# A change to a kernel

A Trainium2 kernel in raw Bass. Each change is traced through the code before it is run; then its result is given, and at the end why.

## The inputs

From the reference program:

~~~python
D_MODEL = 1024
BATCH = 1
SEQ = 256
DEPTH = 2
GRID_W = 64
MEM_LEN = 256
HEAD_DIM = 64
DA_HEADS = 4
DA_VDIM = 2 * HEAD_DIM
DA_QK = DA_HEADS * 2 * HEAD_DIM
DA_V = DA_HEADS * DA_VDIM
Q_BLOCK = 128
NA_HEADS = 8
NA_W = NA_HEADS * HEAD_DIM
NA_WIN_ROWS = 8
NA_WIN_COLS = 16
NA_QCOLS = 16
NA_KCOLS = 32
SC_W = 512
SC_K = 3
N_BRANCH = 3
BRANCH_W = 512
IN_SPLITS = (DA_QK, DA_QK, DA_V, NA_W, NA_W, NA_W, SC_W, SC_W, SC_W, N_BRANCH * D_MODEL)
IN_COLS = 7680
XA_HEADS = 4
XA_DIM = D_MODEL // XA_HEADS
D_FF = 2816
FFN_K = 3
ROPE_THETA = 10000.0
LN_EPS = 1e-5
DEPTH_2 = 1
N_MEM = 256
MAX_POS_OFFSET = 1024
BLOCK = 128
RMS_EPS = 1e-6
NEG_INF = -1e30
MLA_HEADS = 8
MLA_NOPE = 64
MLA_ROPE = 32
MLA_V = 64
MLA_QK_DIM = MLA_NOPE + MLA_ROPE
MLA_Q_RANK = 384
MLA_KV_RANK = 256
MLA_WIDTH = MLA_HEADS * MLA_V
DIL_PAIRS = ((128, 1), (512, 4), (2048, 16))
DIL_GROUPS = 3
DIL_HEADS_PER_GROUP = 4
DIL_HEADS = DIL_GROUPS * DIL_HEADS_PER_GROUP
DIL_HEAD_DIM = 128
MEM_HEADS = 4
def setup_inputs(seed=0):
    out = dict(first_inputs(seed))
    for name, value in second_inputs(seed + 1).items():
        if name != "x":
            out[name + "_2"] = value
    return out
def setup_inputs(seed=0):
    import zlib
    import numpy as np
    out = dict(_drawn_inputs(seed))
    spreads = {}
    factors = {'lam_q1': 4.107,
     'lam_q2': 3.223,
     'lam_k2': 4.772,
     'subln_g': 8.0,
     'rpb': 23.43,
     'ffn_conv_b': 8.0,
     'mla_q_norm_2': 9.408,
     'g_mem_2': 3.516,
     'conv_b_2': 6.963,
     'mla_kv_norm_2': 2.877}
    for name, (base, spread) in spreads.items():
        noise = np.random.default_rng([zlib.crc32(name.encode()), seed]).standard_normal(out[name].shape)
        drawn = base * np.exp(spread * noise) if base else spread * noise
        out[name] = __import__('jax').numpy.asarray(drawn.astype(out[name].dtype))
    for name, factor in factors.items():
        out[name] = (out[name] * factor).astype(out[name].dtype)
    return out
~~~

## The kernel

This version passes the check below. Parts that the changes do not touch are left out, as marked.

~~~python
from contextlib import ExitStack
import numpy as np
import concourse.bass as bass
from concourse import mybir
F32 = mybir.dt.float32
F32R = mybir.dt.float32r
I32 = mybir.dt.int32
ACT = mybir.ActivationFunctionType
ALU = mybir.AluOpType
AX = mybir.AxisListType
P = 128
T = 256
D = 1024
DC = D // P
# ... lines 15 to 33 left out
RPB_H, RPB_R, RPB_C = 8, 15, 31
NJ = 6
def columns(*parts):
    at, n = {}, 0
    for name, width in parts:
        at[name] = n
        n += width
    return at, n
CONST, CONST_N = columns(("ident", P), ("inv", 1), ("eps_ln", 1), ("eps_rms", 1), ("emb_g", DC), ("emb_b", DC),
                         ("rot1", P), ("cos", 2 * T), ("sin", 2 * T), ("ones", P), ("na_mask", 64),
                         ("causal", 384), ("rot2", 96))
CONST_FIRST = CONST["rot1"]
COL1, COL1_N = columns(("ln_g", 3 * DC), ("ln_b", 3 * DC), ("subln", 1), ("one_minus", 1), ("lam_init", 1),
                       ("sc_w", 12), ("ffn_w", 3 * FC), ("ffn_b", FC), ("lam", 256))
COL2, COL2_N = columns(("g_mem", DC), ("g_pre_mix", DC), ("q_norm", 3), ("kv_norm", 2), ("b_gate", 24),
                       ("g_pre_ffn", DC), ("conv_w", 6 * FC), ("conv_b", 2 * FC))
COL_N = max(COL1_N, COL2_N)
SLOPES = np.exp2(-8.0 * np.arange(1, 13, dtype=np.float64) / 12).astype(np.float32).reshape(4, 3).T
COUNTS = {
    "general_full0": (2, 26, 27),
    "general_full1": (2, 26, 26),
    "general_full2": (2, 25, 26),
    "general_full3": (2, 25, 26),
    "weights_half_used": (0, 92, 87),
    "scores_full": (0, 20, 24),
    "probsT_full": (0, 16, 24),
    "attn_out_full": (0, 12, 12),
    "down_full": (0, 4, 4),
    "std_ready": (1, 3, 8),
    "xhat_tile1_ready": (1, 3, 4),
    "general_free0": (2, 26, 27),
    "general_free2": (2, 25, 26),
    "weights_hi_done": (4, 178, 165),
    "xT_gained": (4, 12, 12),
    "general_free1": (2, 26, 26),
    "general_free3": (2, 25, 26),
    "lam_exp": (0, 1, 0),
    "exp_done": (0, 20, 16),
    "probsT_ready": (0, 16, 24),
    "attn_out_read": (0, 12, 12),
    "ya_sq": (0, 1, 0),
    "attn_out_hi": (0, 8, 8),
    "memT_hi_ready": (0, 2, 0),
    "conv_init": (0, 11, 22),
    "silu_done": (0, 11, 11),
    "squares_done": (0, 0, 8),
    "cT_hi_ready": (0, 0, 3),
# ... lines 81 to 87 stand in the diff
    "weights_lo_done": (4, 178, 165),
    "lam_sums": (0, 1, 0),
    "rope_ready": (0, 4, 5),
    "neg_max_ready": (0, 20, 16),
    "probs_ready": (0, 16, 16),
    "yc_ready": (0, 4, 0),
    "scores_read": (0, 8, 20),
    "ya_ready": (0, 4, 0),
    "merge_step": (0, 12, 12),
    "merged_ready": (0, 4, 4),
    "memT_lo_ready": (0, 2, 0),
    "ffn_act_ready": (0, 11, 11),
    "angle_ready": (0, 0, 1),
    "ya_lo_ready": (0, 0, 1),
    "square_sums_ready": (0, 0, 1),
    "z_tile0_added": (0, 0, 1),
    "z_ready": (0, 0, 1),
# ... lines 105 to 111 stand in the diff
    "bias_in": (0, 1, 0),
    "bias_ready": (0, 1, 0),
    "mem2_in": (0, 0, 1),
    "pos_in": (0, 0, 1),
    "dil_in": (0, 0, 1),
    "x_in": (1, 0, 0),
    "const_in": (1, 0, 0),
    "mem_in": (1, 0, 0),
    "weights_landed0": (1, 36, 33),
    "weights_landed1": (1, 36, 33),
    "weights_landed2": (1, 36, 33),
    "weights_landed3": (1, 35, 33),
    "weights_landed4": (1, 35, 32),
    "tables_in": (1, 0, 0),
    "out_done": (0, 0, 2),
}
class Signal:
    def __init__(self, name, sem, unit, stage):
        self.name, self.sem, self.unit, self.stage = name, sem, unit, stage
        self.pro, self.per, self.post = COUNTS.get(name, (0, 0, 0))
    def at(self, n):
        return self.sem, self.unit * (self.stage.base(self) + n + 1)
    def last(self):
        return self.at(self.stage.said[self.name] - 1)
    def more(self):
        self.stage.count(self)
        return self.sem, self.unit
class Stage:
    def __init__(self):
        self.kind, self.layer, self.said, self.seen = "pro", 0, {}, {}
    def enter(self, kind, layer=0):
        self.kind, self.layer, self.said = kind, layer, {}
    def base(self, s):
        if self.kind == "pro":
            return 0
        if self.kind == "layer":
            return s.pro + self.layer * s.per
        return s.pro + DEPTH * s.per
    def count(self, s, k=1):
        self.said[s.name] = self.said.get(s.name, 0) + k
        which = ("pro", "layer", "post").index(self.kind)
        self.seen.setdefault(s.name, [0, 0, 0])[which] += k
def jobs_of(kind):
    sets = {"layer": (("da", 8), ("na", 8), ("xa", 4)), "post": (("mla", 8), ("dil", 4), ("mem", 4))}[kind]
    return [(name, i) for name, n in sets for i in range(n)]
def parts_of(name):
    return 3 if name == "dil" else 1
def build(nc, a, out):
    stage = Stage()
    ctx = ExitStack()
    with ctx:
        def signal(name, unit=1):
            return Signal(name, ctx.enter_context(nc.semaphore(name)), unit, stage)
        sizes = (("raw", RAW * HALF_N), ("w_hi", SPLIT * HALF_N), ("w_lo", SPLIT * HALF_N), ("x", 2 * D), ("z", 2 * D),
                 ("xT_hi", 2 * D), ("xT_lo", 2 * D), ("memT", 2 * D), ("big", 24 * T), ("y", 12 * T),
# ... lines 167 to 180 left out
        x_tok = sb("x_tok", 2 * D, "x")
        z_tok = sb("z_tok", 2 * D, "z")
        xT_hi, xT_lo = (sb(f"xT_{k}_part", 2 * D, f"xT_{k}", dt=F32R) for k in ("hi", "lo"))
        memT = sb("memory_T", 2 * D, "memT")
# ... lines 185 to 197 left out
        rows = area[:, 40 * T:48 * T]
# ... lines 199 to 202 left out
        x3, z3 = mat(x_tok, 0, 2, D), mat(z_tok, 0, 2, D)
# ... lines 204 to 227 left out
        xv = mat(area, 16 * T, 2, D)
# ... lines 229 to 235 left out
        mem2 = mat(area, 12 * T, 2, D)
# ... lines 237 to 240 left out
        junk = mat(yT, 0, 2, D)
        distm = z_tok[:, 0:3 * 384].rearrange("p (g w) -> p g w", g=3)
        dbias = z_tok[:, 3 * 384:5 * 384].rearrange("p (b w) -> p b w", b=2)
        merge_tmp = mat(z_tok, 0, 4, 512)
        gain_tmp = mat(pT, 0, 4, 512)
        mem_tok = mat(area, 0, 2, D)
        block_sums = nst[:, 64:72].rearrange("p (t b) -> p t b", t=2)
        def colp(name, i=0, packed=COL1):
            return col[:, packed[name] + i:packed[name] + i + 1]
        def cconst(name, i=0):
            return const[:, CONST[name] + i:CONST[name] + i + 1]
        ps = [ctx.enter_context(nc.psum_tensor(f"general{b}", [P, 512], F32)) for b in range(4)]
        sc = [ctx.enter_context(nc.psum_tensor(f"scores{b}", [P, 512], F32)) for b in range(2)]
        tp = ctx.enter_context(nc.psum_tensor("probs_transposed", [P, 512], F32))
        po = ctx.enter_context(nc.psum_tensor("attention_out", [P, 512], F32))
        down = [sc[0], sc[1], tp, po]
        const_in = signal("const_in", 16)
        xin = signal("x_in", 16)
        memin = signal("mem_in", 16)
        tables_in = signal("tables_in", 16)
        bias_built = signal("bias_built", 16)
        landed = [signal(f"weights_landed{s}", 16) for s in range(RAW)]
        hi_done = signal("weights_hi_done")
        lo_done = signal("weights_lo_done")
        half_used = signal("weights_half_used")
        x_gained = signal("xT_gained")
        cT_hi = signal("cT_hi_ready")
        out_hi = signal("attn_out_hi")
        mem_hi = signal("memT_hi_ready")
        mem_lo = signal("memT_lo_ready")
        ya_hi_ready = signal("ya_hi_ready")
        ya_lo_ready = signal("ya_lo_ready")
        down_full = signal("down_full")
        z_in = signal("down_product_in")
        cols_in = signal("cols_in", 16)
        rows_in = signal("rows_in", 16)
        bias_in = signal("bias_in", 16)
        bias_ready = signal("bias_ready")
        full = [signal(f"general_full{b}") for b in range(4)]
        free = [signal(f"general_free{b}") for b in range(4)]
        sc_full = signal("scores_full")
        sc_read = signal("scores_read")
        tp_full = signal("probsT_full")
        pT_ready = signal("probsT_ready")
        po_full = signal("attn_out_full")
        po_read = signal("attn_out_read")
        nmax = signal("neg_max_ready")
# ... lines 288 to 294 stand in the diff
        std_ready = signal("std_ready")
        norm_factors = signal("norm_factors_ready")
        xhat0 = signal("xhat_tile0_ready")
        xhat1 = signal("xhat_tile1_ready")
        x_tile0 = signal("x_tile0_ready")
        x_ready = signal("x_ready")
        rope_ready = signal("rope_ready")
        ya_sq = signal("ya_sq")
        ya_ready = signal("ya_ready")
        yc_ready = signal("yc_ready")
        merged_ready = signal("merged_ready")
        merge_step = signal("merge_step")
        conv_init = signal("conv_init")
        silu_done = signal("silu_done")
        act_ready = signal("ffn_act_ready")
        z_ready = signal("z_ready")
        lam_sum = signal("lam_sums")
        lam_exp = signal("lam_exp")
        angle_ready = signal("angle_ready")
        sin_ready = signal("sin_ready")
        dil_in = signal("dil_in", 16)
        pos_in = signal("pos_in", 16)
        mem2_in = signal("mem2_in", 16)
        z_tile0 = signal("z_tile0_added")
        out_ready = signal("out_tile_ready")
        out_done = signal("out_done", 16)
        FILLS, LAST_USE, AT, DOWN_HALF = {}, {}, {}, {}
        ORDER = {"layer": jobs_of("layer"), "post": jobs_of("post")}
        def fill_of(key):
            return FILLS[(stage.kind, key)]
        def need_last_phase(eng):
            for b in range(4):
                eng.wait_ge(*free[b].at(-1))
        def in_phase():
            return {"layer": HALVES_1, "post": HALVES_2}[stage.kind]
        def is_half(h):
            return stage.kind == "post" or not HALVES_1 <= h < PERIOD
        def split_index(h):
            return h - SPLIT - (PERIOD - HALVES_1 if stage.kind == "layer" and h >= PERIOD else 0)
        def when_landed(h):
            skipped = stage.kind == "layer" and h >= PERIOD and h % RAW in [k % RAW for k in range(HALVES_1, PERIOD)]
            return landed[h % RAW].at(h // RAW - 1 - skipped)
        def raw_half(h):
            return raw_ring[:, (h % RAW) * HALF_N:(h % RAW + 1) * HALF_N]
        def hi_half(h):
            return w_hi[:, (h % SPLIT) * HALF_N:(h % SPLIT + 1) * HALF_N]
        def lo_half(h):
# ... lines 342 to 435 left out
        def _(pe):
# ... lines 437 to 667 left out
            for tile in (xhat0, xhat1):
                pe.wait_ge(*tile.at(0))
            to_feature("xT0", z3)
            with pe.Fori(0, DEPTH) as l:
# ... lines 672 to 700 left out
                for tile in (xhat0, xhat1):
                    pe.wait_ge(*tile.at(0))
                to_feature("ln0", z3)
# ... lines 704 to 712 left out
                for tile in (xhat0, xhat1):
                    pe.wait_ge(*tile.at(1))
                to_feature("ln1", z3)
                ffn("ln1")
                for tile in (xhat0, xhat1):
                    pe.wait_ge(*tile.at(2))
                state["bank"] = 0
                to_feature("ln2", z3)
            start_phase("post")
            for tile in (xhat0, xhat1):
                pe.wait_ge(*tile.at(0))
            to_feature("premix", z3)
            for i in range(3):
                linear(("c", i), XT, DC, False, before=as_ready("premix") if i == 0 else None)
            for tile in (xhat0, xhat1):
# ... lines 728 to 731 left out
            for tile in (xhat0, xhat1):
# ... lines 733 to 781 left out
            for tile in (xhat0, xhat1):
                pe.wait_ge(*tile.at(3))
            to_feature("preffn", z3)
            ffn("preffn")
        @block.scalar
        def _(act):
# ... lines 788 to 917 left out
            def layer_norm(n):
# ... lines 919 to 922 left out
                nc.scalar.activation(z3[:, 1, :], z3[:, 1, :], ACT.Identity, bias=nst[:, 23:24],
                                     scale=nst[:, 55:56]).then_inc(*xhat1.more())
# ... lines 925 to 1012 left out
            def scale_tile1(n, dst, src, factor):
                act.wait_ge(*norm_factors.at(n))
                nc.scalar.activation(dst, src, ACT.Copy, scale=factor).then_inc(*xhat1.more())
            mean_square(x3, D, 0, (x_tile0, -1), (x_ready, -1))
            scale_tile1(0, z3[:, 1, :], x3[:, 1, :], nst[:, 17:18])
# ... lines 1018 to 1020 left out
            mean_square(mem2, D, 2)
# ... lines 1022 to 1031 left out
            ins.then_inc(*xhat1.more())
# ... lines 1033 to 1075 left out
            for cb in range(4):
                evacuate(("wo", cb), z3[:, :, cb * T:cb * T + T])
# ... lines 1078 to 1080 left out
                for t in range(2):
                    ins = nc.scalar.activation(junk[:, t, cb * T:cb * T + T], z3[:, t, cb * T:cb * T + T], ACT.Square,
# ... lines 1083 to 1085 left out
            nc.scalar.activation(nst[:, 8:10], nst[:, 0:2], ACT.Sqrt, bias=cconst("eps_rms"),
                                 scale=1.0 / D).then_inc(*std_ready.more())
            reach(("preffn", 0))
            mean_square(x3, D, 2, (z_tile0, 0), (z_ready, 0))
            scale_tile1(4, z3[:, 1, :], x3[:, 1, :], nst[:, 19:20])
# ... lines 1091 to 1094 left out
            for t in range(2):
                for c in range(2):
                    act.wait_ge(*down_full.at(2 * t + c))
                    nc.scalar.activation(z3[:, t, c * 512:c * 512 + 512], down[2 * t + c][:, :],
                                         ACT.Copy).then_inc(*z_in.more())
                act.wait_ge(*z_in.at(2 * t + 1))
                nc.scalar.activation(junk[:, t, :], z3[:, t, :], ACT.Square,
                                     accum_out=nst[:, 4 + t:5 + t]).then_inc(*squares_done.more())
                act.wait_ge(*squares_done.last())
                nc.scalar.activation(nst[:, 12 + t:13 + t], nst[:, 4 + t:5 + t], ACT.Sqrt, bias=cconst("eps_rms"),
                                     scale=1.0 / D).then_inc(*std_ready.more())
        @block.vector
        def _(dve):
            def halves(src):
                return src[:, :].rearrange("p (c w) -> p c w", w=T)
            cursor = {"half": 0}
            def split_to(limit):
                for h in range(cursor["half"], limit):
                    if is_half(h):
                        dve.wait_ge(*hi_done.at(split_index(h)))
                        nc.vector.tensor_tensor(lo_half(h), raw_half(h), hi_half(h).bitcast(F32),
                                                ALU.subtract).then_inc(*lo_done.more())
                cursor["half"] = max(cursor["half"], limit)
            def reach(key):
                split_to(split_limit(AT[(stage.kind, key)]))
            def low(dst, src, hi):
                return nc.vector.tensor_tensor(dst, src, hi.bitcast(F32), ALU.subtract)
            def gains(name, dst, n0, between=None):
                for i in range(DC // 2):
                    reach((name, i))
                    dve.wait_ge(*x_gained.at(n0 + i))
                    src = gain_tmp[:, i, :].rearrange("p (c w) -> p c w", w=T)
                    hi, lo = (part[:, 2 * i:2 * i + 2, :] for part in dst)
                    nc.vector.tensor_copy(hi, src).then_inc(*dve_step.more())
                    dve.wait_ge(*dve_step.last())
                    low(lo, src, hi).then_inc(*read((name, i)))
                    if between:
                        between(i)
            bn = nst[:, 64:112].rearrange("p (t b s) -> p t b s", t=2, b=4)
            def statistics(t, cb):
                return nc.vector.bn_stats(bn[:, t, cb, :], z3[:, t, cb * T:cb * T + T])
            def normalise(n):
                dve.wait_ge(*dve_step.last())
                nc.vector.memset(nst[:, 63:64], 0.0)
                for t in range(2):
                    ins = nc.vector.bn_aggr(nst[:, 48 + 2 * t:50 + 2 * t], bn[:, t, :, :])
                ins.then_inc(*var_ready.more())
                dve.wait_ge(*std_ready.at(n))
                nc.vector.reciprocal(nst[:, 54:56], nst[:, 52:54]).then_inc(*dve_step.more())
                dve.wait_ge(*dve_step.last())
                nc.vector.scalar_tensor_tensor(nst[:, 23:24], nst[:, 50:51], -1.0, nst[:, 55:56],
# ... lines 1146 to 1151 stand in the diff
                    reach((name, cb))
                    dve.wait_ge(*when_full((name, cb)))
                    src = bank_of((name, cb))
                    at = slice(cb * T, cb * T + T)
                    nc.vector.scalar_tensor_tensor(z3[:, :, at], x3[:, :, at], ALPHA, halves(src),
                                                           ALU.mult, ALU.add).then_inc(*read((name, cb)))
                    dve.wait_ge(*when_read((name, cb)))
                    for t in range(2):
                        ins = statistics(t, cb)
                ins.then_inc(*dve_step.more())
                normalise(n)
            def residual_norm_down(k, n):
                dve.wait_ge(*x_ready.at(k))
                for t in range(2):
                    for c in range(2):
                        at = slice(c * 512, c * 512 + 512)
                        dve.wait_ge(*down_full.at(2 * t + c))
                        nc.vector.scalar_tensor_tensor(z3[:, t, at], x3[:, t, at], ALPHA, down[2 * t + c][:, :],
                                                       ALU.mult, ALU.add).then_inc(*dve_step.more())
                        dve.wait_ge(*dve_step.last())
                        for cb in (2 * c, 2 * c + 1):
                            ins = statistics(t, cb)
                ins.then_inc(*dve_step.more())
                normalise(n)
            def rope(n, rot, x_raw, cosine, sine, dst, sc_a, sc_b):
                reach(rot)
                dve.wait_ge(*when_full(rot))
                src = bank_of(rot)
                if n > 0:
                    dve.wait_ge(*rope_ready.at(n - 1))
                nc.vector.tensor_tensor(sc_a, x_raw, cosine, ALU.mult)
                nc.vector.tensor_tensor(sc_b, src[:, :], sine, ALU.mult).then_inc(*read(rot))
                dve.wait_ge(*when_read(rot))
                nc.vector.tensor_tensor(dst, sc_a, sc_b, ALU.add).then_inc(*rope_ready.more())
            def maxima(j):
                name, i = ORDER[stage.kind][j]
                number = NUM[stage.kind][0]
                reach(("scores", j))
                if name in ("na", "mla", "dil"):
                    need_exp_buffer(dve, j)
                for g in range(parts_of(name)):
                    n = number[(j, g)]
                    src = sc[n % 2]
                    e = e_ring[:, (j % 3) * 1152:(j % 3) * 1152 + 1152]
                    if name == "dil":
                        nc.vector.tensor_scalar(dbias[:, g % 2, :], distm[:, g, :], -float(SLOPES[g, i]), None,
                                                       ALU.mult).then_inc(*dve_step.more())
                        dve.wait_ge(*dve_step.last())
                    dve.wait_ge(*sc_full.at(n))
                    if name == "na":
                        for t in range(2):
                            j0 = 2 * (1 - t)
                            ins = nc.vector.scalar_tensor_tensor(
                                e[:, t * T:t * T + T], src[:, t * T:t * T + T], SCALE[name],
                                bias_tab[:, i, j0:j0 + 4, :].rearrange("p j k -> p (j k)"), ALU.mult, ALU.add)
                    elif name == "mla":
                        ins = nc.vector.scalar_tensor_tensor(e[:, 0:384], src[:, 0:384], SCALE[name],
                                                             const[:, CONST["causal"]:CONST["causal"] + 384],
                                                             ALU.mult, ALU.add)
                    elif name == "dil":
                        ins = nc.vector.scalar_tensor_tensor(e[:, g * 384:g * 384 + 384], src[:, 0:384], SCALE[name],
                                                             dbias[:, g % 2, :], ALU.mult, ALU.add)
# ... lines 1214 to 1226 left out
            def normed(j):
# ... lines 1228 to 1233 left out
                if name == "da":
# ... lines 1235 to 1242 left out
                    for t in range(2):
                        ins = nc.vector.scalar_tensor_tensor(exp_views(j, t), exp_views(j - 1, t),
                                                             st("rec", j - 1, t, t + 1), exp_views(j, t),
                                                             ALU.mult, ALU.add)
# ... lines 1247 to 1282 left out
            def gated_conv(chunks):
                for c in chunks:
                    if c == 0:
                        dve.wait_ge(*x_ready.at(-1))
# ... lines 1287 to 1293 left out
                    nc.vector.scalar_tensor_tensor(dst[:, 1:T], src[:, 0:T - 1], w[0], dst[:, 1:T],
                                                   ALU.mult, ALU.add).then_inc(*dve_step.more())
                    dve.wait_ge(*dve_step.last())
                    nc.vector.scalar_tensor_tensor(dst[:, 0:T - 1], src[:, 1:T], w[2], dst[:, 0:T - 1],
                                                   ALU.mult, ALU.add).then_inc(*dve_step.more())
# ... lines 1299 to 1318 left out
            def merge():
                for cb in range(4):
                    for br in range(3):
# ... lines 1322 to 1333 left out
                        nc.vector.tensor_tensor(acc, acc, tmp, ALU.add).then_inc(*merge_step.more())
# ... lines 1335 to 1340 left out
            def ffn(gates_too, packed, w):
                def outer_taps(i, k, which):
# ... lines 1343 to 1345 left out
                    for turn in range(2):
                        for c in range(2):
# ... lines 1348 to 1354 left out
                            ins = nc.vector.scalar_tensor_tensor(d, s, colp(w, 3 * ch + tap, packed), d,
                                                                 ALU.mult, ALU.add)
# ... lines 1357 to 1366 left out
                        dve.wait_ge(*dve_step.last())
                    else:
                        dve.wait_ge(*when_full(("up", i)))
                        src = bank_of(("up", i))
                        nc.vector.tensor_tensor(prod, prod, src[:, :], ALU.mult).then_inc(*read(("up", i)))
                        dve.wait_ge(*when_read(("up", i)))
                    prod = prod.rearrange("p (c w) -> p c w", w=T)
                    hi, lo = (part[:, 2 * (i % 2):2 * (i % 2) + 2, :] for part in YA)
                    if i >= 2:
                        user, n = LAST_USE[(stage.kind, DOWN_HALF[(stage.kind, i - 2)])]
                        dve.wait_ge(*user.at(n))
                    nc.vector.tensor_copy(hi, prod).then_inc(*dve_step.more())
                    dve.wait_ge(*dve_step.last())
                    low(lo, prod, hi).then_inc(*act_ready.more())
                for i in range(FPAIR + 1):
                    if i < FPAIR:
                        outer_taps(i, 0, "gt")
                    if i == FPAIR and not gates_too:
                        reach(("up", i - 1))
                    if i >= 1:
                        product(i - 1)
                    if i < FPAIR and gates_too:
                        outer_taps(i, 1, "up")
            def inverse_std(n, n0):
                dve.wait_ge(*std_ready.at(n))
                nc.vector.reciprocal(nst[:, n0 + 16:n0 + 18], nst[:, n0 + 8:n0 + 10]).then_inc(*norm_factors.more())
                dve.wait_ge(*norm_factors.last())
            def add_normed(t, factor, gain_rows, done):
                dve.wait_ge(*rows_in.at(gain_rows))
                nc.vector.scalar_tensor_tensor(z3[:, t, :], z3[:, t, :], factor, rows[:, 0:D],
                                               ALU.mult, ALU.mult).then_inc(*dve_step.more())
                dve.wait_ge(*dve_step.last())
                nc.vector.tensor_tensor(x3[:, t, :], x3[:, t, :], z3[:, t, :], ALU.add).then_inc(*done.more())
            stage.enter("pro")
            dve.wait_ge(*xin.at(0))
            for t in range(2):
                for cb in range(4):
                    ins = statistics(t, cb)
            ins.then_inc(*dve_step.more())
            normalise(0)
            for i in (1, 3):
                dve.wait_ge(*when_full(("memT", i)))
                nc.vector.tensor_copy(memT3[:, 2 * i:2 * i + 2, :],
                                      halves(bank_of(("memT", i)))).then_inc(*read(("memT", i)))
            def first_split(h):
                dve.wait_ge(*hi_done.at(h))
# ... lines 1413 to 1418 stand in the diff
                dve.wait_ge(*cols_in.at(-1))
                dve.wait_ge(*tables_in.at(-1))
                lam = col[:, COL1["lam"]:COL1["lam"] + 256].rearrange("p (a b w) -> p a b w", a=2, b=2)
                prod = e_ring[:, 0:128].rearrange("p (a w) -> p a w", a=2)
                nc.vector.tensor_tensor(prod, lam[:, :, 0, :], lam[:, :, 1, :], ALU.mult).then_inc(*dve_step.more())
                dve.wait_ge(*dve_step.last())
                nc.vector.tensor_reduce(nst[:, 56:58], prod, AX.X, ALU.add).then_inc(*lam_sum.more())
                nc.vector.tensor_tensor(nst[:, 61:62], colp("subln"), colp("one_minus"), ALU.mult)
                for n in range(4):
                    dst = (qa, ka)[n // 2][:, 2 * (n % 2):2 * (n % 2) + 2, :].rearrange("p c w -> p (c w)")
                    x_raw = raw[:, 2 * n:2 * n + 2, :].rearrange("p c w -> p (c w)")
                    rope(n, ("rot", n), x_raw, cos2, sin2, dst, scratch[:, 0, :], scratch[:, 1, :])
                dve.wait_ge(*lam_exp.at(0))
                nc.vector.tensor_tensor(nst[:, 62:63], nst[:, 59:60], nst[:, 58:59],
                                        ALU.subtract).then_inc(*dve_step.more())
                dve.wait_ge(*dve_step.last())
                nc.vector.tensor_tensor(nst[:, 60:61], nst[:, 62:63], colp("lam_init"),
                                        ALU.subtract).then_inc(*dve_step.more())
                dve.wait_ge(*dve_step.last())
                attention("da", da_fillers, {4: lambda: gated_conv((0,)), 6: lambda: gated_conv((1, 2)),
                                             8: lambda: gated_conv((3,))})
                dve.wait_ge(*bias_ready.at(0))
                attention("na", na_fillers, {2: lambda: ya_norm(0), 3: lambda: ya_norm(1),
                                             4: lambda: ya_norm(2), 5: lambda: ya_norm(3)})
                merge()
                for k in range(2):
                    dve.wait_ge(*mem_hi.at(k))
                    low(MT[1][:, 4 * k:4 * k + 4, :], memT3[:, 4 * k:4 * k + 4, :],
# ... lines 1447 to 1460 stand in the diff
            inverse_std(0, 0)
            nc.vector.tensor_scalar(z3[:, 0, :], x3[:, 0, :], nst[:, 16:17], None, ALU.mult).then_inc(*xhat0.more())
            dve.wait_ge(*cols_in.at(-1))
            gains("premix", XT, 0)
            inverse_std(1, 2)
            nc.vector.tensor_scalar(mem2[:, 0, :], mem2[:, 0, :], nst[:, 18:19], None, ALU.mult).then_inc(*xhat0.more())
            reach(("c", 1))
            dve.wait_ge(*pos_in.at(0))
            ang, trn, red = turns[64:96, :], half_sine[64:96, :], angle[64:96, :]
            nc.vector.tensor_copy(ang, pos_int[64:96, :]).then_inc(*dve_step.more())
            dve.wait_ge(*dve_step.last())
            nc.vector.tensor_scalar(ang, ang, const[64:96, CONST["inv"]:CONST["inv"] + 1], None,
                                    ALU.mult).then_inc(*dve_step.more())
            dve.wait_ge(*dve_step.last())
            nc.vector.tensor_scalar(trn, ang, 1.0 / (2 * np.pi), ROUND, ALU.mult, ALU.add).then_inc(*dve_step.more())
            dve.wait_ge(*dve_step.last())
            nc.vector.tensor_scalar(trn, trn, ROUND, None, ALU.subtract).then_inc(*dve_step.more())
            dve.wait_ge(*dve_step.last())
            nc.vector.scalar_tensor_tensor(red, trn, -TWO_PI[0], ang, ALU.mult, ALU.add).then_inc(*dve_step.more())
            dve.wait_ge(*dve_step.last())
            nc.vector.scalar_tensor_tensor(red, trn, -TWO_PI[1], red, ALU.mult, ALU.add).then_inc(*dve_step.more())
            dve.wait_ge(*dve_step.last())
            nc.vector.scalar_tensor_tensor(red, trn, -TWO_PI[2], red, ALU.mult, ALU.add).then_inc(*dve_step.more())
            dve.wait_ge(*dve_step.last())
            nc.vector.tensor_scalar(red, red, PI_BELOW, -PI_BELOW, ALU.min, ALU.max).then_inc(*angle_ready.more())
            reach(("c", 2))
            gains("mem2T", MT, 4)
            for n, (lo, w) in enumerate(((0, 384), (384, 256))):
                inverse_std(2 + n, 4 + 2 * n)
                ins = nc.vector.tensor_scalar(cz[:, 0, lo:lo + w], cz[:, 0, lo:lo + w],
                                              nst[:, 20 + 2 * n:21 + 2 * n], None, ALU.mult)
            ins.then_inc(*xhat0.more())
            for i in range(3):
                reach(("cT", i))
                dve.wait_ge(*cT_hi.at(i))
                src = bank_of(("cT", i))
                for c in range(2 if i < 2 else 1):
                    k = 2 * i + c
                    g = colp("q_norm", k, COL2) if k < 3 else colp("kv_norm", k - 3, COL2)
                    ins = nc.vector.scalar_tensor_tensor(XO[1][:, k, :], src[:, c * T:c * T + T], g,
                                                         XO[0][:, k, :].bitcast(F32), ALU.mult, ALU.subtract)
                ins.then_inc(*read(("cT", i)))
            dve.wait_ge(*sin_ready.at(0))
            nc.vector.tensor_tensor(turns[64:96, :], half_sine[64:96, :], half_sine[64:96, :],
                                    ALU.mult).then_inc(*dve_step.more())
            dve.wait_ge(*dve_step.last())
            for c in range(2):
                ins = nc.vector.tensor_scalar(cos2[64:96, c * T:c * T + T], turns[64:96, :], -2.0, 1.0,
                                              ALU.mult, ALU.add)
            ins.then_inc(*dve_step.more())
            dve.wait_ge(*dve_step.last())
            for n in range(4):
# ... lines 1513 to 1516 left out
                src = bank_of(src_key)
                if n > 0:
                    dve.wait_ge(*rope_ready.at(n - 1))
                nc.vector.tensor_tensor(scratch[64:96, 0, :], part, cos2[64:96, :], ALU.mult)
                nc.vector.tensor_tensor(scratch[64:96, 1, :], src[64:96, :], sin2[64:96, :],
                                        ALU.mult).then_inc(*read(src_key))
                dve.wait_ge(*when_read(src_key))
                nc.vector.tensor_tensor(part, scratch[64:96, 0, :], scratch[64:96, 1, :],
                                        ALU.add).then_inc(*rope_ready.more())
            reach(("rot2", 4))
            dve.wait_ge(*when_full(("rot2", 4)))
            src = bank_of(("rot2", 4))
            dve.wait_ge(*rope_ready.at(3))
            nc.vector.tensor_tensor(scratch[64:96, 0, 0:T], kraw[64:96, :], cos2[64:96, 0:T], ALU.mult)
            nc.vector.tensor_tensor(scratch[64:96, 1, 0:T], src[64:96, 0:T], sin2[64:96, 0:T],
                                    ALU.mult).then_inc(*read(("rot2", 4)))
            dve.wait_ge(*when_read(("rot2", 4)))
            nc.vector.tensor_tensor(km[64:96, :, :], scratch[64:96, 0:1, 0:T].to_broadcast([32, 8, T]),
                                        scratch[64:96, 1:2, 0:T].to_broadcast([32, 8, T]), ALU.add).then_inc(*rope_ready.more())
            attention("mla", mla_fillers)
            dve.wait_ge(*dil_in.at(0))
            attention("dil", dil_fillers)
            attention("mem", mem_fillers, {1: ya_split})
            merge()
            for cb in range(4):
                reach(("wo", cb))
                dve.wait_ge(*when_read(("wo", cb)))
            dve.wait_ge(*squares_done.at(4))
            nc.vector.tensor_reduce(nst[:, 0:2], block_sums, AX.X, ALU.add).then_inc(*square_sums.more())
            dve.wait_ge(*std_ready.at(4))
            nc.vector.reciprocal(nst[:, 16:18], nst[:, 8:10]).then_inc(*dve_step.more())
            dve.wait_ge(*dve_step.last())
            add_normed(0, nst[:, 16:17], 0, z_tile0)
            add_normed(1, nst[:, 17:18], 0, z_ready)
            dve.wait_ge(*z_tile0.at(0))
            inverse_std(5, 2)
            nc.vector.tensor_scalar(z3[:, 0, :], x3[:, 0, :], nst[:, 18:19], None, ALU.mult).then_inc(*xhat0.more())
            gains("preffn", XT, 8)
            ffn(True, COL2, "conv_w")
            split_to(in_phase())
            for t in range(2):
                dve.wait_ge(*std_ready.at(6 + t))
                nc.vector.reciprocal(nst[:, 20 + t:21 + t], nst[:, 12 + t:13 + t]).then_inc(*dve_step.more())
                dve.wait_ge(*dve_step.last())
                add_normed(t, nst[:, 20 + t:21 + t], 1, out_ready)
        @block.gpsimd
        def _(pool):
# ... lines 1564 to 1583 stand in the diff
                        src = bass.AP(a["rpb"].tensor,
                                      ((l * RPB_H + h) * RPB_R + NJ - 1 - s) * RPB_C + RPB_C // 2,
                                      [[RPB_C, NJ], [-1, 64], [1, 64]])
                        dst = a["bias_scratch"][l, 64 * s:64 * s + 64, h * NJ * 64:(h + 1) * NJ * 64]
                        pool.dma_start(dst.rearrange("p (j k) -> j p k", j=NJ), src).then_inc(*bias_built.more())
            with pool.Fori(0, DEPTH) as l:
                stage.enter("layer", l)
                need_last_phase(pool)
                pool.wait_ge(*bias_built.at(-1))
                pool.dma_start(area[:, 36 * T:48 * T], a["bias_scratch"][l]).then_inc(*bias_in.more())
                pool.wait_ge(*bias_in.at(0))
                table = area[:, 36 * T:48 * T].rearrange("p (a k) -> p a k", k=64)
                pool.wait_ge(*tables_in.at(-1))
                mask = const[:, CONST["na_mask"]:CONST["na_mask"] + 64].unsqueeze(1).to_broadcast([P, 8 * NJ, 64])
                nc.gpsimd.tensor_tensor(table, table, mask, ALU.add).then_inc(*bias_ready.more())
# ... lines 1599 to 1606 stand in the diff
            need_last_phase(pool)
            pool.dma_start(mem2, a["mem_2"].rearrange("b (t p) d -> p (b t) d", p=P)).then_inc(*mem2_in.more())
            pos = bass.AP(a["positions_2"].tensor, 0, [[0, 32], [1, T]])
            pool.dma_start(pos_int[64:96, :], pos).then_inc(*pos_in.more())
            pool.wait_ge(*nmax.at(7))
            pool.dma_start(z_tok[:, 0:3 * 384], a["distm"]).then_inc(*dil_in.more())
            pool.wait_ge(*nmax.at(11))
            load_rows(7)
            pool.wait_ge(*z_ready.at(0))
            load_rows(8)
        @block.sync
        def _(sp):
            def load_half(row, h):
                sp.dma_start(raw_half(h), a["stream"][row]).then_inc(*landed[h % RAW].more())
            stage.enter("pro")
            sp.dma_start(z3, a["x"].rearrange("b (t p) d -> p (b t) d", p=P)).then_inc(*xin.more())
            sp.dma_start(const[:, 0:CONST_FIRST], a["const"][:, 0:CONST_FIRST]).then_inc(*const_in.more())
            sp.dma_start(mem_tok, a["mem"].rearrange("b (t p) d -> p (b t) d", p=P)).then_inc(*memin.more())
            for h in range(RAW):
                load_half(h, h)
            sp.dma_start(const[:, CONST_FIRST:CONST_N], a["const"][:, CONST_FIRST:CONST_N]).then_inc(*tables_in.more())
            def stream(total, first):
                for h in range(RAW, total):
                    if is_half(h):
                        if is_half(h - RAW):
                            sp.wait_ge(*lo_done.at(split_index(h - RAW)))
                        load_half(first + h, h)
            with sp.Fori(0, DEPTH) as l:
                stage.enter("layer", l)
                stream(PERIOD + RAW, l * PERIOD)
            stage.enter("post")
            stream(HALVES_2, DEPTH * PERIOD)
            for t in range(2):
                sp.wait_ge(*out_ready.at(t))
                sp.dma_start(out[0, t * P:t * P + P, :], x3[:, t, :]).then_inc(*out_done.more())
            sp.wait_ge(*out_done.at(1))
    counted = {k: tuple(v) for k, v in stage.seen.items()}
    assert counted == COUNTS, counted
    return stage
def tiles_of(w):
    k, n = w.shape
    if n % TILE_N:
        w = np.concatenate([w, np.zeros((k, TILE_N - n % TILE_N), w.dtype)], 1)
    return w.reshape(k // P, P, -1, TILE_N).transpose(2, 0, 1, 3).reshape(-1, P, TILE_N)
def halves_of(tiles, halves):
    t = np.concatenate(tiles)
    t = np.concatenate([t, np.zeros((halves * HALF_TILES - len(t), P, TILE_N), t.dtype)])
    return t.reshape(halves, HALF_TILES, P, TILE_N).transpose(0, 2, 1, 3).reshape(halves, P, HALF_N)
def stream_of(i):
    out = []
    for l in range(DEPTH):
# ... lines 1658 to 1664 left out
        t += [tiles_of(i["w_mix_out"][l]), tiles_of(kv[:, :D]), tiles_of(i["xa_q"][l]), tiles_of(kv[:, D:]),
# ... lines 1666 to 1687 left out
def ffn_tiles(w_in, w_out, gate_last):
# ... lines 1689 to 1691 left out
    down = w_out.reshape(FC, P, D // TILE_N, TILE_N).transpose(0, 2, 1, 3).reshape(FPAIR, -1, P, TILE_N)
# ... lines 1693 to 1765 left out
def kernel(**inputs):
# ... lines 1767 to 1769 left out
    zero = np.zeros(D, np.float32)
    rows = np.concatenate([i["emb_ln_g"], i["emb_ln_b"]]
                          + [x for l in range(DEPTH) for k in range(3) for x in (i["ln_g"][l, k], i["ln_b"][l, k])]
                          + [i["g_post_mix_2"][0], zero, i["g_post_ffn_2"][0], zero])
    arrays = {"x": i["x"], "mem": i["mem"], "mem_2": i["mem_2"], "positions_2": i["positions_2"],
              "rpb": i["rpb"].reshape(-1), "stream": stream_of(i), "cols": cols_of(i), "const": const_of(i),
              "distm": distances(), "ln_rows": rows}
# ... lines 1777 to 1780 left out
    out = nc.dram_tensor("out_x", (1, T, D), F32, kind="ExternalOutput").ap()
# ... lines 1782 to 1784 left out
~~~

## The check

Each version is built for the chip and then run in the instruction-level simulator with its race detector on. The run must end, and the outputs must be finite and agree with the reference within bounds. A version can fail by a data race, a semaphore race, a deadlock, NaN or inf, wrong values, a read of memory that it has not written, or a refusal by the build. The simulator fills memory that was never written with NaN and refuses most reads of bytes that still belong to an earlier tile.

## Change 1, to the kernel above

~~~diff
--- before.py
+++ after.py
@@ -81,7 +81,7 @@
     "sin_ready": (0, 0, 1),
     "ya_hi_ready": (0, 0, 1),
     "down_product_in": (0, 0, 4),
-    "dve_step": (6, 127, 116),
+    "dve_step": (8, 133, 116),
     "var_ready": (1, 3, 0),
     "norm_factors_ready": (1, 3, 5),
     "xhat_tile0_ready": (1, 3, 4),
@@ -105,7 +105,6 @@
     "out_tile_ready": (0, 0, 2),
     "rows_in": (1, 3, 2),
     "cols_in": (1, 1, 0),
-    "pool_step": (2, 6, 0),
     "x_tile0_ready": (1, 3, 0),
     "x_ready": (1, 3, 0),
     "bias_built": (32, 0, 0),
@@ -288,7 +287,6 @@
         exp_done = signal("exp_done")
         p_ready = signal("probs_ready")
         dve_step = signal("dve_step")
-        pool_step = signal("pool_step")
         squares_done = signal("squares_done")
         square_sums = signal("square_sums_ready")
         var_ready = signal("var_ready")
@@ -1146,6 +1144,15 @@
                                                ALU.mult, ALU.mult).then_inc(*norm_factors.more())
                 nc.vector.tensor_scalar(z3[:, 0, :], z3[:, 0, :], nst[:, 48:49], nst[:, 54:55],
                                         ALU.subtract, ALU.mult).then_inc(*xhat0.more())
+            def next_x(n):
+                dve.wait_ge(*rows_in.at(n))
+                for t in range(2):
+                    dve.wait_ge(*(xhat0, xhat1)[t].at(n))
+                    nc.vector.tensor_tensor(x3[:, t, :], z3[:, t, :], rows[:, 0:D],
+                                            ALU.mult).then_inc(*dve_step.more())
+                    dve.wait_ge(*dve_step.last())
+                    nc.vector.tensor_tensor(x3[:, t, :], x3[:, t, :], rows[:, D:2 * D],
+                                            ALU.add).then_inc(*(x_tile0, x_ready)[t].more())
             def residual_norm(name, k, n):
                 dve.wait_ge(*x_ready.at(k))
                 for cb in range(4):
@@ -1413,6 +1420,7 @@
                 low(lo_half(h), raw_half(h), hi_half(h)).then_inc(*lo_done.more())
             first_split(0)
             gains("xT0", XT, 0, lambda i: first_split(i) if i else None)
+            next_x(0)
             with dve.Fori(0, DEPTH) as l:
                 stage.enter("layer", l)
                 cursor["half"] = SPLIT
@@ -1447,14 +1455,17 @@
                         MT[0][:, 4 * k:4 * k + 4, :]).then_inc(*mem_lo.more())
                 residual_norm("mix", -1, 0)
                 gains("ln0", XT, 0)
+                next_x(0)
                 attention("xa", xa_fillers)
                 residual_norm("xo", 0, 1)
                 gains("ln1", XT, 4)
+                next_x(1)
                 ffn(False, COL1, "ffn_w")
                 split_to(in_phase())
                 residual_norm_down(1, 2)
                 split_to(PERIOD + 1)
                 gains("ln2", XT, 8, lambda i: split_to(PERIOD + 1 + i))
+                next_x(2)
             stage.enter("post")
             cursor["half"] = SPLIT
             dve.wait_ge(*x_ready.at(-1))
@@ -1564,20 +1575,9 @@
             def load_rows(k, first=True):
                 src = bass.AP(a["ln_rows"].tensor, k * (2 * D), [[0, P], [1, 2 * D]])
                 pool.dma_start(rows[:, :], src).then_inc(*rows_in.more())
-            def next_x(norm, rows_n, n):
-                pool.wait_ge(*rows_in.at(rows_n))
-                for t in range(2):
-                    pool.wait_ge(*(xhat0, xhat1)[t].at(norm))
-                    nc.gpsimd.tensor_tensor(x3[:, t, :], z3[:, t, :], rows[:, 0:D],
-                                            ALU.mult).then_inc(*pool_step.more())
-                    pool.wait_ge(*pool_step.last())
-                    nc.gpsimd.tensor_tensor(x3[:, t, :], x3[:, t, :], rows[:, D:2 * D],
-                                            ALU.add).then_inc(*(x_tile0, x_ready)[t].more())
-                pool.wait_ge(*x_ready.at(n))
             stage.enter("pro")
             load_rows(0)
             pool.dma_start(col[:, :], a["cols"][0]).then_inc(*cols_in.more())
-            next_x(0, 0, 0)
             for l in range(DEPTH):
                 for h in range(RPB_H):
                     for s in range(2):
@@ -1599,8 +1599,8 @@
                 for k in range(3):
                     if k == 0:
                         pool.wait_ge(*sc_read.at(READS[("layer", 15, 0)]))
+                    pool.wait_ge(*x_ready.at(k - 1))
                     load_rows(1 + k + 3 * l)
-                    next_x(k, k, k)
                 pool.wait_ge(*x_gained.at(11))
                 pool.dma_start(col[:, :], a["cols"][l + 1]).then_inc(*cols_in.more())
             stage.enter("post")
~~~

### Trace

1. The diff, hunk by hunk.
 - COUNTS: `"dve_step"` goes from (6, 127, 116) to (8, 133, 116).
 - COUNTS: the `"pool_step"` entry, (2, 6, 0), goes away.
 - The declaration of semaphore `pool_step` goes away.
 - A vector-side `next_x(n)` appears. It reads `z3` and `rows`, writes `x3`, waits on `rows_in`, `xhat0`, `xhat1` and `dve_step`, and increments `dve_step`, `x_tile0` and `x_ready`.
 - Vector prologue: `next_x(0)` after `gains("xT0", ...)`.
 - Vector layer: `next_x(0)`, `next_x(1)`, `next_x(2)`, after the gains of ln0, ln1 and ln2.
 - Pool: its `next_x`, with the closing `pool.wait_ge(*x_ready.at(n))`, goes away, as does the prologue call.
 - Pool layer loop: `pool.wait_ge(*x_ready.at(k - 1))` goes before `load_rows(1 + k + 3 * l)`, and the call of `next_x` goes away.

2. Counts. Each call adds two `dve_step` increments, one per tile. The prologue gains 2, so 6 becomes 8. The layer gains 3 x 2 = 6, so 127 becomes 133. `x_tile0` and `x_ready` still get one increment per call, so (1, 3, 0) stands. `rows_in` stays (1, 3, 2). No printed line still uses `pool_step`. The count assertion is met as far as printed lines show.

3. Operands. `nc.vector.tensor_tensor(x3[:, t, :], z3[:, t, :], rows[:, 0:D], ALU.mult)` has three fp32 SBUF operands on 128 partitions, 1024 wide, as `rows` is 8T = 2048 columns. Both inputs start at partition 0, so the different-quadrant hang does not apply. The Trainium skill's VectorE page warns that a same-engine read after write needs a semaphore. Between multiply and add stands `dve.wait_ge(*dve_step.last())`, which closes it.

4. Wait values of `next_x`. In the prologue, `rows_in.at(0)` means one completed DMA (16), and `xhat0.at(0)`, `xhat1.at(0)` mean 1. In layer 0, the calls wait for 2, 3 and 4 completed row loads, and the xhat values are 2, 3 and 4. In layer 1 they are 5, 6 and 7. These match the pool's loads, which come to 1 in the prologue and 3 per layer.

5. Does moving the work to the vector queue close a cycle? Layer call 0 needs `rows_in.at(0)`. The pool issues that load after `sc_read.at(READS[("layer", 15, 0)])`, a score read of the last na job. The vector engine has already passed `attention("na", ...)` there, and `sc_read` does not depend on this call. The second pool wait, `x_ready.at(-1)`, is 1 in layer 0 and 4 in layer 1, both met by an earlier `next_x`. Call 1 needs the load behind `x_ready.at(0)`, which call 0 increments. Call 2 needs the load behind `x_ready.at(1)`, which call 1 increments. The matching xhat increments come from `normalise` and the scalar `layer_norm`, ahead of each call. No cycle appears in the printed lines.

6. Is `x3` ready for its readers? `residual_norm` begins with `dve.wait_ge(*x_ready.at(k))`, with k = -1 and 0, and `residual_norm_down(1, 2)` waits for `x_ready.at(1)`. The post stage has `dve.wait_ge(*x_ready.at(-1))`. The first write of `z3` in each residual step follows such a wait, and therefore the previous `next_x` reads of `z3`. In the other direction, `next_x(n)` overwrites `x3` only after `xhat0.at(n)`, which comes after the residual reads of `x3` through the statistics chain. Both close.

7. Within the three row loads of a layer, is `rows` overwritten under its readers? Load k waits for `x_ready.at(k - 1)`. The increment sits on the add of tile 1, the last reader of `rows[:, D:2 * D]`; the multiplies complete before it through `dve_step`. For k = 0, 1 and 2 the row-to-row order is closed.

8. Does anything else write those bytes? `rows = area[:, 40 * T:48 * T]`. The pool's layer opens with `pool.dma_start(area[:, 36 * T:48 * T], a["bias_scratch"][l])`. With T = 256, the bias load covers columns 9216 to 12288 of `area`, and rows are 10240 to 12288. All of `rows` lies inside the bias load.

9. What stood between the previous reads of `rows` and that load before the change? The reads ran on the pool, and each call ended in `pool.wait_ge(*x_ready.at(n))`, so they were complete before the pool reached the bias load. That wait left with the removed block. The new `x_ready.at(k - 1)` stands later in the layer body, after the bias load and the mask add.

10. Follow layer 1. The pool's queue at the end of layer 0 is: wait `x_ready.at(1)` (value 3), `load_rows(3)`, wait `x_gained.at(11)`, column DMA, then layer 1's `need_last_phase(pool)`, wait `bias_built.at(-1)`, bias DMA. The reader of the load-3 rows is the vector's `next_x(2)` of layer 0, which raises `x_ready` to 4. No wait in this list asks for 4.

11. Can `need_last_phase` supply the order? It waits for `free[b].at(-1)` on four banks, the last bank reads of the phase. On the vector engine, the ln2 `free` increments are on `low(lo, src, hi).then_inc(*read((name, i)))` inside `gains("ln2", ...)`, ahead of `next_x(2)`. `next_x` reads no PSUM bank and increments no `free`. So the four `free` counts can be complete with `next_x(2)` not started. `x_gained.at(11)` is the gain copy that `gains` itself waits for, also earlier. `bias_built.at(-1)` is 32 prologue DMAs, long complete.

12. Might a left-out scalar line give the order indirectly? It would have to wait for the layer's final `x_ready` and then complete a bank's last free of the same phase. But the last `gains` frees are vector instructions ahead of `next_x(2)`, and the ln2 transposes are the last banks that `pe` fills in the layer. The loop is a per-engine `Fori`, with nothing in the printed lines joining the engines at its edge. The order is missing.

13. The size of the window in layer 1: after the last `free` increment, the vector engine has one more `split_to` and then the four `[128, 1024]` fp32 `tensor_tensor` operations of `next_x(2)` to run, each of the four (1024 + 151) / 0.96 = about 1.2 us by the skill's formula, near 5 us for the four. The pool needs only a few queue steps before it issues a 128-partition DMA. Actual overlap is likely, and bias values could enter `x3` as gain or offset. Either way, the write and the reads have no ordering edge.

14. Layer 0 has the same gap against the prologue call. The bias load waits for prologue `free` counts and `bias_built`, neither of which follows the vector `next_x(0)`. The 32 scratch DMAs may make it harmless in time, but they are no edge from those reads.

15. Remaining places. The post stage's `mem2` load covers area 12T to 20T, not `rows`. The `distm` load into `z_tok` waits for `nmax.at(7)`, produced after the vector passed `x_ready.at(-1)`. `load_rows(7)` waits for `nmax.at(11)`. These close.

16. Weighing. Counts, operands, deadlock and `x3` ordering hold. The missing order between the vector reads of `rows` in `next_x` and the pool's bias DMA into area 36T to 48T is present on every schedule. The race detector should report it before any comparison of values. The forecast is a data race on SBUF.

Verdict before the run: it fails with a data race (chance of passing: 4 in 100).

### Result

The version failed with a data race.

~~~text
RaceCondition: Single-core race (core 0)
WRITE(attention_area_67) without proper synchronization with prior op READ(attention_area_67) which is DVE instruction #31, but this WRITE is only synchronized with DVE instructions through #27. The current op is SDMA packets on SWDGE queue 0 (qPoolDynamic) engines 0,1,2,3,4,5,6,7,8,9,10,11,12,13,14,15 (#34 on engine 0).
Prior Instruction I-12520 : DVE TensorTensor wait:S[xhat_tile1_ready]>=1 out=[dt.float32@x_tok_52_set+1024:[[2048, 128], [1, 1024]]] in=[dt.float32@z_tok_53_set+1024:[[2048, 128], [1, 1024]], dt.float32@attention_area_67_set+10240:[[12288, 128], [1, 1024]]] op=AluOpType.mult  update:S[dve_step]++1
Current Instruction I-15611 :  PL DMACopy out=[dt.float32@attention_area_67_set+9216:[[12288, 128], [1, 3072]], R64[Pool_bcreg0_lo:Pool_bcreg0_hi]] in=[dt.float32@bias_scratch_set:R[Pool_tmp_15609][[3072, 128], [1, 3072]], R64[Pool_bcreg0_lo:Pool_bcreg0_hi]] queue=qPoolDynamic mode=Copy oob_is_err=True cce_op=AluOpType.bypass single_packet=False ant_dge_precooked=False  update:S[bias_in]+=16
~~~

## Trying a fix

Step 14 found it: DVE #31 is tile 1's multiply in the prologue `next_x(0)`, reading `area` from 10240; the layer 0 bias DMA from 9216, I-15611, is ordered only through DVE #27. Step 10 is the same gap in layer 1; one wait serves both.

~~~diff
--- before.py
+++ after.py
@@ -1591,4 +1591,5 @@
                 need_last_phase(pool)
                 pool.wait_ge(*bias_built.at(-1))
+                pool.wait_ge(*x_ready.at(-1))
                 pool.dma_start(area[:, 36 * T:48 * T], a["bias_scratch"][l]).then_inc(*bias_in.more())
                 pool.wait_ge(*bias_in.at(0))
~~~

Before the bias DMA the wait asks for 1 in layer 0 and 4 in layer 1, the tile 1 adds that end every earlier read of `rows`. Their row loads are issued before it, so no cycle appears, and a wait changes no count. The remaining risk is a second race in left-out scalar or vector lines, over `z_tok` or `x_tok`, that the first report hid; it looks small. Chance of passing: 88 in 100.

The patched version passed the check.

The run confirms that the one added wait closes the reported race and shows neither a second race nor a deadlock in the simulator; the patched version was not run on a chip. The patch cures the fault and keeps the move to the vector engine. The wait adds only the order that the shared bytes need, between the reads of `rows` and the bias load. The same wait ahead of `need_last_phase(pool)` would serve too. No run removed the layer 1 order alone.

## Why change 1 failed

The rule is in the message and in the Trainium skill's architecture overview: engines synchronize only through semaphores, and unsynchronized access to the same memory is a real hazard. Before the change the pool itself read `rows` and ended with `pool.wait_ge(*x_ready.at(n))`, so its bias load followed the reads. A chip has the same missing order and could read bias bytes as gain or offset; that is not run.

The trace in hindsight. The forecast was right, by the right cause. Step 8 found the overlap, step 9 the lost wait, and step 11 excluded `free` as a substitute.

Step 10 followed layer 1, while the message names the prologue pair that step 14 treated briefly. The statement there that the 32 DMAs are no edge from those reads is borne out. The layer 1 pair follows from the printed lines but no message names it. Step 12 asked whether a left-out scalar line could supply the order in layer 1 and argued from the printed lines that it could not; no run tests that argument. The patched version runs to its end with the one added wait, which also settles the deadlock question of step 5 for the simulator.

To carry over. When reads move from one engine to another and the old engine's wait goes with them, check every later write, by any engine or DMA, that was ordered behind those reads only by the old engine's queue or by that wait. Look for bytes overlapping the moved operands under any view of the buffer, including in the next loop trip. Each such write needs another order behind the moved reads.
